# A change to a kernel

A Trainium2 kernel in raw Bass. Each change is traced through the code before it is run; then its result is given, and at the end why.

## The inputs

From the reference program:

~~~python
D_MODEL = 1024
BATCH = 1
SEQ = 128
DEPTH = 2
DEC_BATCH = 1
DEC_SEQ = 512
PAST_LEN = 128
GRID_W = 64
D_CONV = 512
CONV_WIDTH = 31
N_HEADS = 4
HEAD_DIM = 64
V_DIM = 2 * HEAD_DIM
D_QK = N_HEADS * 2 * HEAD_DIM
D_ATTN = N_HEADS * V_DIM
D_MIX = D_CONV + D_ATTN
D_IN = 2 * D_CONV + 2 * D_QK + D_ATTN
N_EXPERTS = 16
EC_FACTOR = 2
D_EXPERT = 1024
ROPE_BASE = 10000.0
ROPE_AXIS = HEAD_DIM // 2
EPS = 1e-6
Q_BLOCK = 128
kernel_name = "hymba_conformer_diffattn_ec_dit_step"
_drawn_inputs = setup_inputs
def setup_inputs(seed: int = 0) -> dict:
    key = jax.random.key(seed)
    ks = jax.random.split(key, 32)
    def nrm(k, shape, scale):
        return jax.random.normal(k, shape, jnp.float32) * scale
    gain = lambda k, shape: 1.0 + nrm(k, shape, 0.01)
    return {
        "x_prompt": nrm(ks[0], (BATCH, SEQ, D_MODEL), 1.0),
        "x_sample": nrm(ks[1], (DEC_BATCH, DEC_SEQ, D_MODEL), 1.0),
        "c": nrm(ks[2], (DEC_BATCH, D_MODEL), 1.0),
        "cache_k": nrm(ks[3], (DEC_BATCH, DEPTH, PAST_LEN, N_HEADS, 2, HEAD_DIM), 1.0),
        "cache_v": nrm(ks[4], (DEC_BATCH, DEPTH, PAST_LEN, N_HEADS, V_DIM), 1.0),
        "c_ctx": nrm(ks[5], (D_MODEL,), 1.0),
        "norm1_g": gain(ks[6], (DEPTH, D_MODEL)),
        "w_mod": nrm(ks[7], (DEPTH, D_MODEL, 6 * D_MODEL), 0.5 * D_MODEL ** -0.5),
        "b_mod": nrm(ks[8], (DEPTH, 6 * D_MODEL), 0.02),
        "w_in": nrm(ks[9], (DEPTH, D_MODEL, D_IN), D_MODEL ** -0.5),
        "conv_w": nrm(ks[10], (DEPTH, CONV_WIDTH, D_CONV), CONV_WIDTH ** -0.5),
        "conv_b": nrm(ks[11], (DEPTH, D_CONV), 0.02),
        "conv_ln_g": gain(ks[12], (DEPTH, D_CONV)),
        "conv_ln_b": nrm(ks[13], (DEPTH, D_CONV), 0.02),
        "lambda_q1": nrm(ks[14], (DEPTH, HEAD_DIM), 0.1),
        "lambda_k1": nrm(ks[15], (DEPTH, HEAD_DIM), 0.1),
        "lambda_q2": nrm(ks[16], (DEPTH, HEAD_DIM), 0.1),
        "lambda_k2": nrm(ks[17], (DEPTH, HEAD_DIM), 0.1),
        "subln_g": gain(ks[18], (DEPTH, V_DIM)),
        "w_out": nrm(ks[19], (DEPTH, D_MIX, D_MODEL), D_MIX ** -0.5),
        "norm2_g": gain(ks[20], (DEPTH, D_MODEL)),
        "w_router": nrm(ks[21], (DEPTH, D_MODEL, N_EXPERTS), D_MODEL ** -0.5),
        "w_gate": nrm(ks[22], (DEPTH, N_EXPERTS, D_MODEL, D_EXPERT), D_MODEL ** -0.5),
        "w_up": nrm(ks[23], (DEPTH, N_EXPERTS, D_MODEL, D_EXPERT), D_MODEL ** -0.5),
        "w_down": nrm(ks[24], (DEPTH, N_EXPERTS, D_EXPERT, D_MODEL), D_EXPERT ** -0.5),
        "final_norm_g": gain(ks[25], (D_MODEL,)),
    }
def setup_inputs(seed=0):
    import zlib
    import numpy as np
    out = dict(_drawn_inputs(seed))
    spreads = {}
    factors = {'norm1_g': 5.74,
     'conv_b': 6.766,
     'conv_ln_g': 8.0,
     'conv_ln_b': 8.0,
     'lambda_k2': 2.717,
     'subln_g': 8.0,
     'norm2_g': 6.4,
     'final_norm_g': 5.554}
    for name, (base, spread) in spreads.items():
        noise = np.random.default_rng([zlib.crc32(name.encode()), seed]).standard_normal(out[name].shape)
        drawn = base * np.exp(spread * noise) if base else spread * noise
        out[name] = __import__('jax').numpy.asarray(drawn.astype(out[name].dtype))
    for name, factor in factors.items():
        out[name] = (out[name] * factor).astype(out[name].dtype)
    return out
~~~

## The kernel

This version passes the check below. Parts that the changes do not touch are left out, as marked.

~~~python
import math
from contextlib import ExitStack
import numpy as np
import concourse.bass as bass
from concourse import mybir
D = 1024
DEPTH = 2
N_CTX, N_LAT, PAST = 128, 512, 128
N_TOK = N_CTX + N_LAT
H, HD = 4, 64
VD = 2 * HD
D_CONV, TAPS = 512, 31
# ... lines 13 to 15 left out
CAP_CTX, CAP_LAT = 2 * N_CTX // EXPERTS, 2 * N_LAT // EXPERTS
CAP = CAP_LAT + CAP_CTX
EPS = 1e-6
P = 128
KD = D // P
TILES = N_TOK // P
CH = D_CONV // P
HALO = TAPS // 2
U_LEN = HALO + N_CTX + HALO + N_LAT + HALO
C_LEN = N_CTX + HALO + N_LAT
LAT0 = N_CTX + HALO
# ... lines 27 to 30 left out
MOD_ORDER = (0, 1, 2, 3, 4, 5, 10, 11, 6, 7, 8, 9)
MOD_FIRST = 4
BLK = BANK // P
# ... lines 34 to 43 left out
MOD_LIST = ([(0, m) for m in MOD_ORDER] + [(1, m) for m in MOD_ORDER[:MOD_FIRST]],
            [(1, m) for m in MOD_ORDER[MOD_FIRST:]])
MOD_EARLY = (MOD_FIRST, 0)
MOD_BLOCK = 8
MOD_GROUP = 4
MOD_COLS = 2 * MOD_GROUP
ATT = TILES * H
OUT_TILES = (1, 2, 3, 4, 0)
C_BMOD, C_N1, C_N2, C_CB, C_LG, C_LB, C_SUB, C_ALL = 0, 48, 56, 64, 68, 72, 76, 77
class Signal:
    def __init__(self, sem, per_layer, unit=1):
        self.sem, self.per_layer, self.unit = sem, per_layer, unit
    def at(self, layer, n):
        return self.sem, (n + layer * self.per_layer) * self.unit
def build(nc, x_prompt, x_sample, c, cache_k, cache_v, c_ctx, norm1_g, w_mod, b_mod, w_in, conv_w, conv_b,
          conv_ln_g, conv_ln_b, lambda_q1, lambda_k1, lambda_q2, lambda_k2, subln_g, w_out, norm2_g,
          w_router, w_gate, w_up, w_down, final_norm_g, rope_cos, rope_sin,
          y_prompt, y_sample, new_cache_k, new_cache_v):
# ... lines 62 to 66 left out
    with ctx:
        def sb(name, shape, dt=f32):
            return ctx.enter_context(nc.sbuf_tensor(name, shape, dt))
        def signal(name, per_layer=0, unit=1):
            return Signal(ctx.enter_context(nc.semaphore(name)), per_layer, unit)
        x_res = nc.dram_tensor("x_res", (N_TOK, D), f32, kind="Internal").ap()
        x_unit = nc.dram_tensor("x_unit", (N_TOK, D), f32, kind="Internal").ap()
        ring = sb("weight_ring", [P, SLOTS, UNIT])
        free_slots = ring[:, SLOTS - 2:SLOTS, :].rearrange("p s n -> p (s n)")
        mix = sb("mix", [P, KD, N_TOK])
        u_gate = sb("u_gate", [P, CH * U_LEN])
        u = u_gate[:, :].rearrange("p (c n) -> p c n", c=CH)
        gate1 = u_gate[:, 0:2 * D].rearrange("p (v n) -> p v n", v=2)
        qk = sb("qk", [P, 2, H, N_TOK])
        q_t, k_t = qk[:, 0], qk[:, 1]
        qk_flat = qk[:, :, :, :].rearrange("p a h n -> p (a h n)")
        picked = qk_flat[0:CAP, 0:D]
        added = qk_flat[0:CAP, 2 * D:3 * D]
        v_sb = sb("v_sb", [P, TILES * BANK])
        v_tok = v_sb[:, :].rearrange("p (t n) -> p t n", t=TILES)
        h2_t = v_sb[:, 0:D].rearrange("p (k n) -> p k n", k=KD)
        picked_t = v_sb[:, D:D + KD * CAP].rearrange("p (k n) -> p k n", k=KD)
        x_all = qk_flat.rearrange("p (t n) -> p t n", t=TILES)
        mix_flat = mix[:, :, :].rearrange("p k n -> p (k n)")
        hid = mix_flat[:, 0:KD * CAP].rearrange("p (k n) -> p k n", k=KD)
        silu_g = mix_flat[:, KD * CAP:2 * KD * CAP].rearrange("p (b n) -> p b n", b=2)
        result_t = mix_flat[:, 2 * KD * CAP:3 * KD * CAP].rearrange("p (k n) -> p k n", k=KD)
        x_tile = sb("x_tile", [P, 2, D])
        x_norm = sb("x_norm", [P, D])
        conv_tmp = sb("conv_tmp", [P, 2, C_LEN])
        key_rows = x_tile[:, 1, 0:BANK]
# ... lines 98 to 100 left out
        prob = free_slots[:, o:o + 4 * N_TOK].rearrange("p (b c n) -> p b c n", b=2, c=2)
        a_row = free_slots[:, o + 4 * N_TOK:o + 6 * N_TOK].rearrange("p (b n) -> p b n", b=2)
        a_col = free_slots[:, o + 6 * N_TOK:o + 7 * N_TOK]
        conv_rstd = rope_tmp[:, 0:2, :].rearrange("p b n -> p (b n)")[:, 0:C_LEN]
        gate2_cols = free_slots[:, o + 7 * N_TOK:o + 7 * N_TOK + KD * CAP].rearrange("p (k n) -> p k n", k=KD)
        assert o + 7 * N_TOK + KD * CAP <= 2 * UNIT
# ... lines 107 to 112 left out
        gate2 = sb("gate2", [CAP, D])
# ... lines 114 to 127 left out
        mod_rows = x_tile[:, 0, 0:BANK]
# ... lines 129 to 134 left out
        scale1 = sb("scale1", [P, DEPTH, KD, 2])
        scale2 = sb("scale2", [P, KD, 2])
        ssq = sb("ssq", [P, TILES + 1])
        mean_sq = sb("mean_sq", [P, TILES + 1])
        rstd = sb("rstd", [P, TILES + 1])
# ... lines 140 to 151 left out
        pick_space = qk_flat[0:EXPERTS, 4 * D:4 * D + N_TOK + 3 * CAP]
        aff_t = pick_space[:, 0:N_TOK]
        top_v = pick_space[:, N_TOK:N_TOK + CAP]
        top_f = pick_space[:, N_TOK + CAP:N_TOK + 2 * CAP]
        top_i = pick_space[:, N_TOK + 2 * CAP:N_TOK + 3 * CAP].bitcast(u32)
        row_idx = sb("row_idx", [CAP, EXPERTS], u32)
        gsel = sb("gsel", [CAP, EXPERTS])
        ps = ctx.enter_context(nc.psum_tensor("ps", [P, 8, BANK], f32))
# ... lines 160 to 175 left out
        expert_loaded = [signal(f"expert_loaded{i}", EXPERTS, 16) for i in range(6)]
        expert_used = signal("expert_used", 6 * EXPERTS)
        mod_rows_done = signal("mod_rows_done", len(MOD_LIST[0]))
        mod_rows_copied = signal("mod_rows_copied", len(MOD_LIST[0]) // MOD_GROUP)
        mod_cols_done = signal("mod_cols_done", len(MOD_LIST[0]) // MOD_GROUP)
        mod1_ready = signal("mod1_ready", 1)
# ... lines 182 to 190 stand in the diff
        h_hi_ready = signal("h_hi_ready", TILES)
        halo_zero = signal("halo_zero", 1)
        proj_done = signal("proj_done", BLOCKS)
        proj_copied = signal("proj_copied", BLOCKS)
        glu_ready = signal("glu_ready", CH)
        rope_ready = signal("rope_ready", 2)
# ... lines 197 to 255 left out
        y_ready = signal("y_ready")
        y_stored = signal("y_stored", unit=16)
# ... lines 258 to 260 left out
        def halves(bank):
            return ps[:, bank, 0:BLK * CAP].rearrange("p (f n) -> p f n", f=BLK)
        def score_rows(s):
            at = 3 * (s % 2) * BANK
            flat = ps[:, :, :].rearrange("p b n -> p (b n)")
            if s < H:
                return flat[:, at:at + 4 * BANK].rearrange("p (m n) -> p m n", m=2)[:, :, 0:N_CTX]
            return flat[:, at:at + 2 * MAP_STEP].rearrange("p (m n) -> p m n", m=2)[:, :, 0:N_TOK]
        def tokens(t):
            return slice(t * P, (t + 1) * P)
# ... lines 271 to 286 left out
        def _(sp):
            def rows8(w):
                return w.rearrange("(k p) n -> p k n", p=P)
            def proj_unit(l, i):
                sp.dma_start(ring[:, PROJ_SLOTS[l][i % 2], :].rearrange("p (k n) -> p k n", k=KD),
                             rows8(w_in[l])[:, :, PROJ_ORDER[i] * BANK:(PROJ_ORDER[i] + 1) * BANK])\
                  .then_inc(proj_loaded[i % 2].sem, 16)
            def mod_unit(l, u):
                layer, m = MOD_LIST[l][u]
                sp.dma_start(ring[:, mod_slot(l, u), :].rearrange("p (k n) -> p k n", k=KD),
                             rows8(w_mod[layer])[:, :, m * BANK:(m + 1) * BANK])\
                  .then_inc(mod_loaded[mod_slot(l, u)].sem, 16)
            def out_unit(l, half):
                sp.dma_start(ring[:, OUT_SLOTS[l][half], :].rearrange("p (k n) -> p k n", k=KD // 2),
# ... lines 301 to 304 left out
            def expert_unit(l, e, i):
                sp.dma_start(ring[:, UNIT_SLOTS[l][i], :].rearrange("p (k n) -> p k n", k=KD // 2), expert_src(l, e, i))\
                  .then_inc(expert_loaded[i].sem, 16)
            sp.dma_start(cond_rows[0:KD, :], c_ctx.rearrange("(k p) -> k p", p=P)).then_inc(cond_loaded.sem, 16)
            sp.dma_start(cond_rows[KD:2 * KD, :], c[0].rearrange("(k p) -> k p", p=P)).then_inc(cond_loaded.sem, 16)
            for l in range(DEPTH):
# ... lines 311 to 313 left out
                for i in range(2):
                    if l == 0:
                        sp.wait_ge(*mod_rows_done.at(l, i + 1))
                    else:
                        sp.wait_ge(*expert_used.at(l - 1, 6 * (EXPERTS - 1) + i + 1))
                    proj_unit(l, i)
                for u in range(first, first + 2):
                    if l == 0:
# ... lines 322 to 327 stand in the diff
                    proj_unit(l, i)
                for n in range(MOD_BLOCK, BLOCKS):
                    u = mod_at(l, n)
                    if u is not None and u + 2 < units:
                        sp.wait_ge(*mod_rows_done.at(l, u + 1))
                        mod_unit(l, u + 2)
                    if n == 3 * BLK - 1:
                        sp.wait_ge(*proj_done.at(l, n + 1))
                        proj_unit(l, 4)
                    if n == 4 * BLK - 1:
                        sp.wait_ge(*proj_done.at(l, n + 1))
                        out_unit(l, 0)
                sp.wait_ge(*proj_done.at(l, BLOCKS))
                out_unit(l, 1)
                for i in range(6):
                    if i < 2:
                        sp.wait_ge(*mod_rows_done.at(l, units - 1 + i))
                    elif i == 2:
                        sp.wait_ge(*pv_done.at(l, ATT))
                        sp.wait_ge(*gates_transposed.at(l, 2))
                        sp.wait_ge(*conv_out_ready.at(l, 1))
                    elif i == 4:
                        sp.wait_ge(*out_lo_used.at(l, 1))
                    elif i == 5:
                        sp.wait_ge(*out_done.at(l, TILES))
                    expert_unit(l, 0, i)
                with sp.Fori(1, EXPERTS) as e:
# ... lines 355 to 360 stand in the diff
            pe.wait_ge(*cond_loaded.at(0, 2))
            nc.tensor.transpose(ps[:, 0, 0:2 * KD], cond_rows, ident[0:2 * KD, 0:2 * KD])\
              .then_inc(setup_transposed.sem, 1)
            pe.wait_ge(*rows_loaded.at(0, 8))
            for l in range(DEPTH):
                nc.tensor.transpose(ps[:, 7, l * TAPS * CH:(l + 1) * TAPS * CH], conv_rows[:, l, :],
# ... lines 367 to 377 left out
            def modulation_rows(l, u):
                pe.wait_ge(mod_loaded[mod_slot(l, u)].sem, 16 * mod_loads(l, u))
                g = u % MOD_GROUP
                if g == 0 and l + u > 0:
                    pe.wait_ge(*mod_rows_copied.at(l, u // MOD_GROUP))
                w = ring[:, mod_slot(l, u), :].rearrange("p (k n) -> p k n", k=KD)
                at = MOD_COLS - 2 - 2 * g
                for k in range(KD):
                    c = k % 4
                    last = nc.tensor.matmul(ps[c * STRIP:(c + 1) * STRIP, 6, :], cond_silu[:, k, at:at + STRIP],
                                            w[:, k, :], start=(k < 4 and g == 0),
                                            stop=(k >= 4 and g == MOD_GROUP - 1))
                last.then_inc(mod_rows_done.sem, 1)
            def modulation_cols(l, group):
# ... lines 392 to 396 left out
                last.then_inc(mod_cols_done.sem, 1)
            def block_modulation(l, n):
                u = mod_at(l, n - 1)
                if u is not None and u % MOD_GROUP == MOD_GROUP - 1:
                    modulation_cols(l, u // MOD_GROUP)
# ... lines 402 to 404 left out
            def transpose_x(l, t):
                pe.wait_ge(*x_norm_ready.at(l, t + 1))
                if t >= 3:
                    pe.wait_ge(*h_lo_ready.at(l, t - 2))
                    pe.wait_ge(*h_hi_ready.at(l, t - 2))
                for k in range(KD):
                    last = nc.tensor.transpose(ps[:, 2 * (t % 3) + k // 4, tokens(k % 4)],
                                               x_all[:, t, tokens(k)], ident[:])
                last.then_inc(x_transposed.sem, 1)
            for l in range(DEPTH):
                if l == 0:
                    pe.wait_ge(*par_ready.at(0, 1))
                for u in range(MOD_EARLY[l]):
                    modulation_rows(l, u)
                    if u == 1:
                        for t in range(3):
                            transpose_x(l, t)
                if MOD_EARLY[l]:
# ... lines 423 to 437 stand in the diff
                                mix[:, k, cols], start=(k == 0), stop=(k == KD - 1))
                    last.then_inc(proj_done.sem, 1)
                    block_modulation(l, n)
                def conv_means():
                    pe.wait_ge(*conv_ready.at(l, CH))
                    if l == 0:
                        pe.wait_ge(*past_copied.at(0, 1))
                    for c0, c1, bank in ((LAT0, C_LEN, 1), (0, N_CTX, 3)):
                        for j in range(CH):
                            last = nc.tensor.matmul(ps[:, bank, 0:c1 - c0], ones[:], acc[:, j, c0:c1],
                                                    start=(j == 0), stop=(j == CH - 1))
                    last.then_inc(mean_ready.sem, 1)
                def conv_squares():
                    for j in range(CH):
# ... lines 452 to 454 left out
                        for c0, c1, bank in ((LAT0, C_LEN, 5), (0, N_CTX, 3)):
                            last = nc.tensor.matmul(ps[:, bank, 0:c1 - c0], ones[:], conv_tmp[:, j % 2, c0:c1],
# ... lines 457 to 475 left out
                pe.wait_ge(*mod_rows_copied.at(l, len(MOD_LIST[l]) // MOD_GROUP))
                for h in range(H):
                    last = nc.tensor.transpose(ps[:, 6, tokens(h)], k_t[:, h, 0:N_CTX], ident[:])
# ... lines 479 to 482 left out
                def scores(s):
# ... lines 484 to 488 left out
                    dst = score_rows(s)
                    if t == 0:
                        for m in range(2):
                            last = nc.tensor.matmul(dst[:, m, :], q[m], k[m][:, 0:N_CTX], start=True, stop=True)
                    else:
                        past = [past_k_t[m * HD:(m + 1) * HD, l, h, :] for m in range(2)]
                        nc.tensor.matmul(dst[:, 1, 0:P], q[1], k[1][:, N_CTX:2 * P], start=True, stop=True)\
                          .then_inc(shared_bank_done.sem, 1)
                        nc.tensor.matmul(dst[:, 0, 0:N_LAT], q[0], k[0][:, N_CTX:N_TOK], start=True, stop=True)
                        nc.tensor.matmul(dst[:, 1, P:N_LAT], q[1], k[1][:, 2 * P:N_TOK], start=True, stop=True)
                        nc.tensor.matmul(dst[:, 1, N_LAT:N_TOK], q[1], past[1], start=True, stop=True)
                        pe.wait_ge(*shared_bank_done.at(l, s - H + 1))
                        last = nc.tensor.matmul(dst[:, 0, N_LAT:N_TOK], q[0], past[0], start=True, stop=True)
                    last.then_inc(scores_done.sem, 1)
                def transposes(s):
# ... lines 504 to 506 left out
                    for j in range(1 if s < H else TILES):
                        if j == 4:
                            pe.wait_ge(*o_copied.at(l, s))
                        dst = ps[:, 6, tokens(j)] if j < 4 else ps[:, 7, 0:P]
                        last = nc.tensor.transpose(dst, a_row[:, s % 2, tokens(j)], ident[:])
# ... lines 512 to 681 left out
        def _(act):
            for src, at in ((b_mod, C_BMOD), (norm1_g, C_N1), (norm2_g, C_N2), (conv_b, C_CB),
# ... lines 684 to 693 left out
            def copy_mod_rows(l, group):
                act.wait_ge(*mod_rows_done.at(l, (group + 1) * MOD_GROUP))
                if l + group > 0:
                    act.wait_ge(*mod_cols_done.at(l, group))
                nc.scalar.activation(mod_rows, ps[:, 6, :], ACT.Copy).then_inc(mod_rows_copied.sem, 1)
            def block_mod_rows(l, n):
                u = mod_at(l, n)
# ... lines 701 to 706 stand in the diff
                        act.wait_ge(*mod1_ready.at(l, 1))
                    for k in range(4, KD):
                        last = nc.scalar.activation(mix[:, k, tokens(t)], ps[:, 2 * (t % 3) + 1, tokens(k - 4)],
# ... lines 710 to 724 stand in the diff
                for n, (i, b) in enumerate(BLOCK_LIST):
                    lat, con = ps[:, 2 * (n % 3), :], ps[:, 2 * (n % 3) + 1, 0:N_CTX]
                    act.wait_ge(*proj_done.at(l, n + 1))
                    if i == 0:
                        if b == 0:
                            act.wait_ge(*halo_zero.at(l, 1))
                        nc.scalar.activation(u[:, b, HALO + LAT0:HALO + LAT0 + N_LAT], lat, ACT.Copy)
                        last = nc.scalar.activation(u[:, b, HALO:HALO + N_CTX], con, ACT.Copy)
                    elif i == 1:
# ... lines 734 to 736 left out
                        last = nc.scalar.activation(conv_tmp[:, b % 2, 0:N_CTX], con, ACT.Sigmoid)
                    else:
                        dst, scale = (k_t, 1.0) if i == 2 else (q_t, HD ** -0.5)
                        nc.scalar.activation(dst[:, b, N_CTX:N_TOK], lat, ACT.Copy, scale=scale)
                        last = nc.scalar.activation(dst[:, b, 0:N_CTX], con, ACT.Copy, scale=scale)
                    last.then_inc(proj_copied.sem, 1)
                    block_mod_rows(l, n)
                def square_conv():
                    for j in range(CH):
# ... lines 746 to 748 left out
                        for c0, c1 in ((0, N_CTX), (LAT0, C_LEN)):
                            last = nc.scalar.activation(conv_tmp[:, j % 2, c0:c1], acc[:, j, c0:c1], ACT.Square)
                        last.then_inc(squared.sem, 1)
                def conv_std():
                    act.wait_ge(*square_used.at(l, CH))
                    act.wait_ge(*rope_ready.at(l, 2))
                    for c0, c1, bank in ((LAT0, C_LEN, 5), (0, N_CTX, 3)):
                        last = nc.scalar.activation(conv_rstd[:, c0:c1], ps[:, bank, 0:c1 - c0], ACT.Sqrt,
# ... lines 757 to 777 left out
                def conv_out():
                    for j in range(CH):
                        act.wait_ge(*conv_normed.at(l, j + 1))
                        for cols, src in ((slice(0, N_CTX), slice(0, N_CTX)), (slice(N_CTX, N_TOK), slice(LAT0, C_LEN))):
                            last = nc.scalar.activation(mix[:, j, cols], acc[:, j, src], ACT.Silu,
# ... lines 783 to 785 left out
                def exps(s):
                    t, b = s // H, s % 2
                    n = N_TOK if t > 0 else N_CTX
                    act.wait_ge(*neg_m_ready.at(l, s + 1))
                    for m in range(2):
                        last = nc.scalar.activation(prob[:, b, m, 0:n], score_rows(s)[:, m, :], ACT.Exp,
                                                    bias=neg_m[:, b, m:m + 1], accum_out=row_sum[:, b, m:m + 1])
# ... lines 793 to 800 left out
                for s in range(ATT):
                    n = N_TOK if s >= H else N_CTX
# ... lines 803 to 823 left out
                def unit_rows(i):
# ... lines 825 to 828 left out
                    nc.scalar.activation(x_norm[:], x_tile[:, i % 2, :], ACT.Square,
                                         accum_out=ssq[:, TILES:TILES + 1]).then_inc(ssq2_ready.sem, 1)
                    act.wait_ge(*rstd2_ready.at(l, i + 1))
                    nc.scalar.activation(x_norm[:], x_tile[:, i % 2, :], ACT.Copy, scale=rstd[:, TILES:TILES + 1])\
# ... lines 833 to 844 left out
                def router_exp(i):
                    act.wait_ge(*r_max_ready.at(l, i + 1))
                    nc.scalar.activation(r_exp[:], ps[:, 6, 0:EXPERTS], ACT.Exp, bias=r_max[:],
                                         accum_out=r_sum[:]).then_inc(r_exp_ready.sem, 1)
# ... lines 849 to 858 left out
                with act.Fori(0, EXPERTS) as e:
# ... lines 860 to 864 left out
                    for half in range(2):
                        if half == 0:
                            act.wait_ge(*result_lo_done.at(l, e + 1))
                        else:
                            act.wait_ge(*expert_used.at(l, e * 6 + 6))
                        nc.scalar.activation(result_t[:, half * BLK:(half + 1) * BLK, :], halves(4 + half), ACT.Copy)\
# ... lines 871 to 884 stand in the diff
            steps = [0]
            def step(ins):
                ins.then_inc(dve_step.sem, 1)
                steps[0] += 1
                return steps[0]
            def own(n):
                dve.wait_ge(dve_step.sem, n)
            def setup_columns():
                dve.wait_ge(*consts_ready.at(0, 2))
                nc.vector.tensor_reduce(pair_sum[:], ident[:].rearrange("p (c n) -> p n c", c=4)[:, 0:MOD_COLS, :], AX, ALU.add)
# ... lines 895 to 900 left out
            def setup_lambda():
                dve.wait_ge(*misc_loaded.at(0, 4 * DEPTH + 3 * DEPTH + 2))
                own(step(nc.vector.tensor_tensor(lam_prod, lam_rows[:, :, 0:4:2, :], lam_rows[:, :, 1:4:2, :], ALU.mult)))
                nc.vector.tensor_reduce(lam_e[:], lam_prod, AX, ALU.add).then_inc(lam_summed.sem, 1)
# ... lines 905 to 910 left out
            def setup_constants():
                dve.wait_ge(*lam_exped.at(0, 1))
                for l in range(DEPTH):
                    nc.vector.tensor_scalar(neg_lam[:, l:l + 1], lam_e[:, l, 1:2], lam_e[:, l, 0:1], -lam_init[l],
                                            ALU.subtract, ALU.add)
                    last = nc.vector.tensor_scalar(sub_cols[:, l:l + 1], par_cols[:, l, C_SUB:C_SUB + 1],
                                                   1.0 - lam_init[l], None, ALU.mult)
                last.then_inc(setup_copied.sem, 1)
            setup_columns()
            for l in range(DEPTH):
                def take_mod(at, layer, units):
                    lo, n = units[0] * BLK, len(units) * BLK
                    g, shape = at % MOD_GROUP, [P, len(units), BLK, 2]
                    col = MOD_COLS * BLK * (at // MOD_GROUP)
                    bias = par_cols[:, layer, C_BMOD + lo:C_BMOD + lo + n].rearrange("p (g b) -> p g b", b=BLK)
                    src = ps[:, 7, col:col + MOD_COLS * BLK].rearrange("p (b g v) -> p g b v", b=BLK, v=2)
                    dst = mod[:, layer, lo:lo + n, :].rearrange("p (g b) v -> p g b v", b=BLK)
                    return nc.vector.tensor_tensor(dst, src[:, g:g + len(units)], bias.unsqueeze(3).to_broadcast(shape),
                                                   ALU.add)
                def gain(dst, layer, q, at):
# ... lines 931 to 949 stand in the diff
                        last = nc.vector.tensor_scalar(mix[:, k, tokens(t)], ps[:, 2 * (t % 3), tokens(k)],
# ... lines 951 to 956 stand in the diff
                    dve.wait_ge(*proj_copied.at(l, block_no(1, b) + 1))
                    for ucol, col, n in ((HALO, 0, N_CTX), (HALO + LAT0, LAT0, N_LAT)):
                        dst = u[:, b, ucol:ucol + n]
                        last = nc.vector.tensor_tensor(dst, dst, conv_tmp[:, b % 2, col:col + n], ALU.mult)
                    last.then_inc(glu_ready.sem, 1)
                done = [0] * CH
                def taps(chunks, t0, t1):
                    for t in range(t0, t1):
                        for j in chunks:
                            w = conv_cols[:, l, t * CH + j:t * CH + j + 1]
                            src = u[:, j, t:t + C_LEN]
                            if t == 0:
                                dve.wait_ge(*glu_ready.at(l, j + 1))
                                ins = nc.vector.tensor_scalar(acc[:, j, :], src, w,
                                                              par_cols[:, l, C_CB + j:C_CB + j + 1],
                                                              ALU.mult, ALU.add)
                            else:
                                own(done[j])
                                ins = nc.vector.scalar_tensor_tensor(acc[:, j, :], src, w, acc[:, j, :],
                                                                     ALU.mult, ALU.add)
                            if t == TAPS - 1:
                                ins.then_inc(conv_ready.sem, 1)
                            else:
                                done[j] = step(ins)
                def rotate(i):
                    x = (k_t, q_t)[i][:, :, N_CTX:N_TOK]
# ... lines 983 to 985 left out
                    own(step(last))
                    nc.vector.tensor_tensor(x, x, cos_sb[:].unsqueeze(1).to_broadcast([P, H, N_LAT]), ALU.mult)
                    own(step(nc.vector.tensor_tensor(rope_tmp, rope_tmp,
                                                     sin_sb[:].unsqueeze(1).to_broadcast([P, H, N_LAT]), ALU.mult)))
                    nc.vector.tensor_tensor(x, x, rope_tmp, ALU.add).then_inc(rope_ready.sem, 1)
# ... lines 991 to 1003 left out
                for j in range(CH):
                    for c0, c1, bank in ((LAT0, C_LEN, 1), (0, N_CTX, 3)):
                        last = nc.vector.scalar_tensor_tensor(acc[:, j, c0:c1], ps[:, bank, 0:c1 - c0], -1.0 / D_CONV,
                                                              acc[:, j, c0:c1], ALU.mult, ALU.add)
# ... lines 1008 to 1011 left out
                for c0, c1 in ((0, N_CTX), (LAT0, C_LEN)):
                    last = nc.vector.reciprocal(conv_rstd[:, c0:c1], conv_rstd[:, c0:c1])
                own(step(last))
                for j in range(CH):
                    for c0, c1 in ((0, N_CTX), (LAT0, C_LEN)):
                        last = nc.vector.tensor_tensor(acc[:, j, c0:c1], acc[:, j, c0:c1], conv_rstd[:, c0:c1], ALU.mult)
                    last.then_inc(conv_normed.sem, 1)
                first, units = MOD_EARLY[l], len(MOD_LIST[l])
                dve.wait_ge(*mod_cols_done.at(l, units // MOD_GROUP))
                take_mod(first, l, MOD_ORDER[4:6])
                take_mod(first + 2, l, MOD_ORDER[6:8])
                own(step(take_mod(first + 4, l, MOD_ORDER[8:12])))
                if l + 1 < DEPTH:
                    own(step(take_mod(first + 8, l + 1, MOD_ORDER[:MOD_FIRST])))
                    gain(scale1[:, l + 1], l + 1, 1, C_N1).then_inc(mod1_ready.sem, 1)
                own(step(gain(scale2[:], l, 4, C_N2)))
                for dst, q, src in ((shift2_x, 3, mod[:, l]), (scale2_x, 0, scale2)):
                    cols = src[:, q * KD:(q + 1) * KD, :]
                    nc.vector.tensor_copy(dst[:, :, 0:CAP_LAT], cols[:, :, 1:2].to_broadcast([P, KD, CAP_LAT]))
                    last = nc.vector.tensor_copy(dst[:, :, CAP_LAT:CAP],
                                                 cols[:, :, 0:1].to_broadcast([P, KD, CAP_CTX]))
# ... lines 1033 to 1043 left out
                def o_norm(t):
                    b = t % 2
                    own(step(nc.vector.tensor_tensor(o_sq[:], o_tok[:, b], o_tok[:, b], ALU.mult)))
                    own(step(nc.vector.tensor_reduce(o_ss[:, b, :], o_sq[:], AX, ALU.add)))
                    nc.vector.tensor_scalar(o_ss[:, b, :], o_ss[:, b, :], 1.0 / VD, EPS, ALU.mult, ALU.add)\
                      .then_inc(o_mean_sq_ready.sem, 1)
                def o_scale(t):
                    b = t % 2
                    dve.wait_ge(*o_rstd_ready.at(l, t + 1))
                    nc.vector.tensor_tensor(o_tok[:, b], o_tok[:, b],
                                            o_rstd[:, b, :].unsqueeze(2).to_broadcast([P, H, VD]), ALU.mult)\
                      .then_inc(o_normed.sem, 1)
                def take_o(s):
                    dve.wait_ge(*pv_done.at(l, s + 1))
                    nc.vector.tensor_scalar(o_tok[:, (s // H) % 2, s % H, :], ps[:, 7, tokens(1)],
                                            row_r[:, s % 3, 0:1], None, ALU.mult)\
# ... lines 1060 to 1065 left out
                for s in range(ATT):
                    b = s % 2
                    n = N_TOK if s >= H else N_CTX
                    dve.wait_ge(*probs_ready.at(l, s + 1))
                    own(step(nc.vector.reciprocal(row_r[:, s % 3, :], row_sum[:, b, :])))
                    own(step(nc.vector.scalar_tensor_tensor(row_c[:, b:b + 1], row_sum[:, b, 0:1], neg_lam[:, l:l + 1],
                                                            row_r[:, s % 3, 1:2], ALU.mult, ALU.mult)))
                    nc.vector.scalar_tensor_tensor(a_row[:, b, 0:n], prob[:, b, 1, 0:n], row_c[:, b:b + 1],
                                                   prob[:, b, 0, 0:n], ALU.mult, ALU.add)\
# ... lines 1075 to 1085 left out
                out_tmp = conv_tmp[:, :, :].rearrange("p b n -> p (b n)")[:, 0:D]
                def x2(i):
# ... lines 1088 to 1092 left out
                    own(step(nc.vector.tensor_tensor(out_tmp, y, gate1[:, vec(OUT_TILES[i]), :], ALU.mult)))
                    dve.wait_ge(*x_loaded[b].at(l, i // 2 + 1))
                    nc.vector.tensor_tensor(x_tile[:, b, :], x_tile[:, b, :], out_tmp, ALU.add)\
                      .then_inc(x2_ready.sem, 1)
                def mean_square(i):
                    dve.wait_ge(*ssq2_ready.at(l, i + 1))
                    nc.vector.tensor_scalar(mean_sq[:, TILES:TILES + 1], ssq[:, TILES:TILES + 1], 1.0 / D, EPS,
                                            ALU.mult, ALU.add).then_inc(mean_sq2_ready.sem, 1)
                def h2_lo(i):
# ... lines 1102 to 1105 left out
                    for k in range(4):
                        last = nc.vector.tensor_scalar(h2_t[:, k, :], ps[:, 4, tokens(k)], scale2[:, k, v:v + 1],
                                                       mod[:, l, 3 * KD + k, v:v + 1], ALU.mult, ALU.add)
# ... lines 1109 to 1113 left out
                def affinity(i):
                    dve.wait_ge(*r_exp_ready.at(l, i + 1))
                    own(step(nc.vector.reciprocal(r_sum[:], r_sum[:])))
                    nc.vector.tensor_scalar(aff[:], r_exp[:], r_sum[:], None, ALU.mult).then_inc(aff_ready.sem, 1)
# ... lines 1118 to 1122 left out
                def top_rounds(cols, at, rounds, n):
                    left = aff_t[:, cols]
                    for r in rounds:
                        i = at + 8 * r
                        own(step(nc.vector.max(top_v[:, i:i + 8], left)))
                        found = nc.vector.max_index(top_i[:, i:i + 8], top_v[:, i:i + 8], left)
                        if r + 1 == n:
                            own(step(found))
                        else:
                            own(step(nc.vector.match_replace(left, top_v[:, i:i + 8], left, -1.0)))
                def top_latent(r0, r1):
                    top_rounds(slice(N_CTX, N_TOK), 0, range(r0, r1), CAP_LAT // 8)
# ... lines 1135 to 1161 left out
                top_rounds(slice(0, N_CTX), CAP_LAT, range(CAP_CTX // 8), CAP_CTX // 8)
                own(step(nc.vector.tensor_copy(top_f, top_i)))
                nc.vector.tensor_scalar_add(top_f[:, 0:CAP_LAT], top_f[:, 0:CAP_LAT], float(N_CTX))\
# ... lines 1165 to 1169 left out
                def modulate_picked(e):
                    dve.wait_ge(*picked_transposed.at(l, e + 1))
                    dst = picked_t.rearrange("p (a k) n -> p a k n", a=2)
# ... lines 1173 to 1175 left out
                    nc.vector.tensor_tensor(dst, src, sc, ALU.mult).then_inc(picked_scaled.sem, 1)
                    dve.wait_ge(*picked_scaled.at(l, e + 1))
                    nc.vector.tensor_tensor(dst, dst, sh, ALU.add).then_inc(picked_ready.sem, 1)
                def gated_hidden(e):
                    for half in range(2):
                        dve.wait_ge(*expert_used.at(l, e * 6 + 4))
                        dve.wait_ge(*silu_ready.at(l, e * 2 + half + 1))
                        nc.vector.tensor_tensor(hid[:, half * BLK:(half + 1) * BLK, :],
                                                silu_g[:, half, :].rearrange("p (f n) -> p f n", f=BLK),
                                                halves(2 + half), ALU.mult).then_inc(hid_ready.sem, 1)
                def gated_result(e):
                    dve.wait_ge(*result_back.at(l, e + 1))
                    dve.wait_ge(*residual_written[0].at(l, e + 3))
                    nc.vector.scalar_tensor_tensor(added, ps[0:CAP, 6:8, :].rearrange("p b n -> p (b n)"),
                                                   gsel[:, bass.ds(e, 1)], gate2[:], ALU.mult, ALU.mult)\
                      .then_inc(result_taken.sem, 1)
                modulate_picked(0)
                with dve.Fori(0, EXPERTS) as e:
                    gated_hidden(e)
# ... lines 1195 to 1206 stand in the diff
        def _(pool):
            steps = [0]
            def step(ins):
                ins.then_inc(pool_step.sem, 1)
                steps[0] += 1
                return steps[0]
            def own(n):
                pool.wait_ge(pool_step.sem, n)
            def inv_sqrt(dst, src, ready):
                nc.gpsimd.tensor_tensor(dst, src, neg_half[:, 0:src.shape[1]], ALU.pow).then_inc(ready.sem, 1)
            nc.gpsimd.memset(eps[:], EPS)
            nc.gpsimd.memset(neg_half[:], -0.5)
            own(step(nc.gpsimd.memset(ident[:], 0.0)))
# ... lines 1220 to 1223 left out
            def load_x(dst, l, t, loaded):
                src = input_rows(t) if l == 0 else x_res[tokens(t), :]
                pool.dma_start(dst, src).then_inc(loaded.sem, 16)
# ... lines 1227 to 1233 left out
                    pool.dma_start(past_v[:, l, :], cache_v[0, l].rearrange("t h d -> t (h d)"))\
                        .then_inc(misc_loaded.sem, 16)
                    pool.dma_start(router[:, l], w_router[l].rearrange("(k p) e -> p k e", p=P))\
                        .then_inc(misc_loaded.sem, 16)
                pool.dma_start(cos_sb[:], rope_cos).then_inc(misc_loaded.sem, 16)
                pool.dma_start(sin_sb[:], rope_sin).then_inc(misc_loaded.sem, 16)
# ... lines 1240 to 1247 stand in the diff
                if l == 0:
                    load_misc()
                pool.wait_ge(*mod_cols_done.at(l, len(MOD_LIST[l]) // MOD_GROUP))
                load_x(x_tile[:, 0, :], l, OUT_TILES[0], x_loaded[0])
                pool.wait_ge(*cache_stored.at(l, 2))
                load_x(x_tile[:, 1, :], l, OUT_TILES[1], x_loaded[1])
                def o_inv_sqrt(t):
                    pool.wait_ge(*o_mean_sq_ready.at(l, t + 1))
                    inv_sqrt(o_rstd[:, t % 2, :], o_ss[:, t % 2, :], o_rstd_ready)
                for t in range(TILES):
                    o_inv_sqrt(t)
                for i in range(TILES):
                    b = i % 2
                    pool.wait_ge(*x2_ready.at(l, i + 1))
                    pool.dma_start(x_res[tokens(OUT_TILES[i]), :], x_tile[:, b, :])\
                        .then_inc(residual_written[b].sem, 16)
                    pool.wait_ge(*mean_sq2_ready.at(l, i + 1))
                    inv_sqrt(rstd[:, TILES:TILES + 1], mean_sq[:, TILES:TILES + 1], rstd2_ready)
                    if i + 2 < TILES:
                        pool.wait_ge(*residual_written[b].at(l, i // 2 + 1))
                        pool.wait_ge(*unit_row_ready.at(l, i + 1))
                        load_x(x_tile[:, b, :], l, OUT_TILES[i + 2], x_loaded[b])
# ... lines 1270 to 1280 left out
                if l == DEPTH - 1:
                    pool.dma_start(h2_t.rearrange("p k n -> p (k n)"),
                                   final_norm_g.rearrange("(a n) -> a n", a=1).to_broadcast([P, D]))\
# ... lines 1284 to 1286 left out
                for e in range(EXPERTS):
                    pool.wait_ge(*residual_written[0].at(l, 3 + e))
                    pool.wait_ge(*result_taken.at(l, e + 2))
                    nc.gpsimd.indirect_dma_start(
                        out=x_res, out_offset=bass.IndirectOffsetOnAxis(ap=row_idx[:, e:e + 1], axis=0),
                        in_=added, in_offset=None, compute_op=ALU.add)\
                      .then_inc(residual_written[0].sem, 16)
                    if e + 2 <= EXPERTS:
                        gather(e + 2)
# ... lines 1296 to 1303 stand in the diff
_OUTS = [((1, N_CTX, D), 'float32'), ((1, N_LAT, D), 'float32'), ((1, DEPTH, N_CTX, H, 2, HD), 'float32'),
         ((1, DEPTH, N_CTX, H, VD), 'float32')]
def rope_constants():
    t = np.arange(N_LAT)
    inv = np.float32(ROPE_BASE) ** (-np.arange(0, ROPE_AXIS, 2, dtype=np.float32) / np.float32(ROPE_AXIS))
    p = np.arange(P)
    pos = np.where((p[:, None] % HD) < ROPE_AXIS, (t // GRID_W)[None, :], (t % GRID_W)[None, :]).astype(np.float32)
# ... lines 1311 to 1331 left out
~~~

## The check

Each version is built for the chip and then run in the instruction-level simulator with its race detector on. The run must end, and the outputs must be finite and agree with the reference within bounds. A version can fail by a data race, a semaphore race, a deadlock, NaN or inf, wrong values, a read of memory that it has not written, or a refusal by the build. The simulator fills memory that was never written with NaN and refuses most reads of bytes that still belong to an earlier tile.

## Change 1, to the kernel above

~~~diff
--- before.py
+++ after.py
@@ -182,9 +182,9 @@
         mod2_ready = signal("mod2_ready", 1)
         tile_loaded = [signal(f"tile_loaded{t}", 1, 16) for t in range(TILES)]
         x_loaded = [signal(f"x_loaded{b}", 3 - b, 16) for b in range(2)]
-        ssq_ready = signal("ssq_ready", 1)
-        mean_sq_ready = signal("mean_sq_ready", 1)
-        rstd_ready = signal("rstd_ready", 1)
+        ssq_ready = signal("ssq_ready", TILES)
+        mean_sq_ready = signal("mean_sq_ready", TILES)
+        rstd_ready = signal("rstd_ready", TILES)
         x_norm_ready = signal("x_norm_ready", TILES)
         x_transposed = signal("x_transposed", TILES)
         h_lo_ready = signal("h_lo_ready", TILES)
@@ -322,6 +322,8 @@
                         sp.wait_ge(*mod_rows_done.at(l, u - 1))
                     else:
                         sp.wait_ge(*expert_used.at(l - 1, 6 * (EXPERTS - 1) + 5 + u))
+                        for t in range(TILES):
+                            sp.wait_ge(*tile_loaded[t].at(l, 1))
                     mod_unit(l, u)
                 for i in range(2, 4):
                     sp.wait_ge(*proj_done.at(l, block_no(i - 2, BLK - 1) + 1))
@@ -355,6 +357,11 @@
                     for i in range(6):
                         sp.wait_ge(*expert_used.at(l, e * 6 + (i - 5)))
                         expert_unit(l, e, i)
+            for t in range(TILES):
+                sp.wait_ge(*y_ready.at(0, t + 1))
+                dst = y_prompt[0] if t == 0 else y_sample[0, (t - 1) * P:t * P, :]
+                sp.dma_start(dst, x_all[:, t, :]).then_inc(y_stored.sem, 16)
+            sp.wait_ge(*y_stored.at(0, TILES))
         @block.tensor
         def _(pe):
             pe.wait_ge(*consts_ready.at(0, 2))
@@ -423,15 +430,18 @@
                     modulation_cols(l, 0)
                 for t in range(3 if MOD_EARLY[l] else 0, TILES):
                     transpose_x(l, t)
-                pe.wait_ge(*h_lo_ready.at(l, TILES))
-                pe.wait_ge(*h_hi_ready.at(l, TILES))
+                pe.wait_ge(*h_lo_ready.at(l, TILES - 1))
+                pe.wait_ge(*h_hi_ready.at(l, TILES - 1))
                 for n, (i, b) in enumerate(BLOCK_LIST):
                     if b == 0:
                         pe.wait_ge(*proj_loaded[i % 2].at(l, i // 2 + 1))
                     w = ring[:, PROJ_SLOTS[l][i % 2], :].rearrange("p (k n) -> p k n", k=KD)
                     if n >= 3:
                         pe.wait_ge(*proj_copied.at(l, n - 2))
-                    for bank, cols in ((0, slice(N_CTX, N_TOK)), (1, slice(0, N_CTX))):
+                    for bank, cols in ((1, slice(0, N_CTX)), (0, slice(N_CTX, N_TOK))):
+                        if n == 0 and bank == 0:
+                            pe.wait_ge(*h_lo_ready.at(l, TILES))
+                            pe.wait_ge(*h_hi_ready.at(l, TILES))
                         for k in range(KD):
                             last = nc.tensor.matmul(
                                 ps[:, 2 * (n % 3) + bank, 0:cols.stop - cols.start], w[:, k, tokens(b)],
@@ -701,6 +711,12 @@
                 if u is not None and u % MOD_GROUP == MOD_GROUP - 1:
                     copy_mod_rows(l, u // MOD_GROUP)
             for l in range(DEPTH):
+                def square_tile(t):
+                    act.wait_ge(*tile_loaded[t].at(l, 1))
+                    if t > 0:
+                        act.wait_ge(*ssq_ready.at(l, t))
+                    nc.scalar.activation(x_tile[:, 1, :], x_all[:, t, :], ACT.Square, accum_out=ssq[:, t:t + 1])\
+                      .then_inc(ssq_ready.sem, 1)
                 def h_hi(t):
                     act.wait_ge(*x_transposed.at(l, t + 1))
                     if t == 0:
@@ -710,15 +726,19 @@
                                                     ACT.Identity, scale=scale1[:, l, k, vec(t):vec(t) + 1],
                                                     bias=mod[:, l, k, vec(t):vec(t) + 1])
                     last.then_inc(h_hi_ready.sem, 1)
-                for t in range(TILES):
-                    act.wait_ge(*tile_loaded[t].at(l, 1))
-                    last = nc.scalar.activation(mix_flat[:, t * D:(t + 1) * D], x_all[:, t, :], ACT.Square,
-                                               accum_out=ssq[:, t:t + 1])
-                last.then_inc(ssq_ready.sem, 1)
                 if MOD_EARLY[l]:
+                    for t in range(TILES):
+                        square_tile(t)
                     copy_mod_rows(l, 0)
-                for t in range(TILES):
-                    h_hi(t)
+                    for t in range(TILES):
+                        h_hi(t)
+                else:
+                    for t in range(3):
+                        square_tile(t)
+                    for t in range(TILES):
+                        h_hi(t)
+                        if t + 3 < TILES:
+                            square_tile(t + 3)
                 if l == 0:
                     act.wait_ge(*lam_summed.at(0, 1))
                     nc.scalar.activation(lam_e[:], lam_e[:], ACT.Exp).then_inc(lam_exped.sem, 1)
@@ -871,14 +891,10 @@
                           .then_inc(result_copied.sem, 1)
             for t in range(TILES):
                 act.wait_ge(*tile_loaded[t].at(DEPTH, 1))
-                last = nc.scalar.activation(mix_flat[:, t * D:(t + 1) * D], x_all[:, t, :], ACT.Square,
-                                               accum_out=ssq[:, t:t + 1])
-            last.then_inc(ssq_ready.sem, 1)
-            for t in range(TILES):
-                act.wait_ge(*y_ready.at(0, t + 1))
-                dst = y_prompt[0] if t == 0 else y_sample[0, (t - 1) * P:t * P, :]
-                act.dma_start(dst, x_all[:, t, :]).then_inc(y_stored.sem, 16)
-            act.wait_ge(*y_stored.at(0, TILES))
+                if t > 0:
+                    act.wait_ge(*ssq_ready.at(DEPTH, t))
+                nc.scalar.activation(x_tile[:, 1, :], x_all[:, t, :], ACT.Square, accum_out=ssq[:, t:t + 1])\
+                  .then_inc(ssq_ready.sem, 1)
             act.wait_ge(*cache_stored.at(DEPTH - 1, 2))
         @block.vector
         def _(dve):
@@ -931,19 +947,15 @@
                     g = par_cols[:, layer, at:at + KD].unsqueeze(2).to_broadcast([P, KD, 2])
                     return nc.vector.scalar_tensor_tensor(dst, mod[:, layer, q * KD:(q + 1) * KD, :], 1.0, g,
                                                           ALU.add, ALU.mult)
-                dve.wait_ge(*ssq_ready.at(l, 1))
-                nc.vector.tensor_scalar(mean_sq[:, 0:TILES], ssq[:, 0:TILES], 1.0 / D, EPS,
-                                        ALU.mult, ALU.add).then_inc(mean_sq_ready.sem, 1)
-                dve.wait_ge(*rstd_ready.at(l, 1))
-                for t in range(TILES):
+                def tile_mean_square(t):
+                    dve.wait_ge(*ssq_ready.at(l, t + 1))
+                    nc.vector.tensor_scalar(mean_sq[:, t:t + 1], ssq[:, t:t + 1], 1.0 / D, EPS,
+                                            ALU.mult, ALU.add).then_inc(mean_sq_ready.sem, 1)
+                def normalise(t):
+                    dve.wait_ge(*rstd_ready.at(l, t + 1))
                     nc.vector.tensor_scalar(x_all[:, t, :], x_all[:, t, :], rstd[:, t:t + 1], None, ALU.mult)\
                       .then_inc(x_norm_ready.sem, 1)
-                if l == 0:
-                    dve.wait_ge(*mod_cols_done.at(0, MOD_FIRST // MOD_GROUP))
-                    own(step(take_mod(0, 0, MOD_ORDER[:MOD_FIRST])))
-                    gain(scale1[:, 0], 0, 1, C_N1).then_inc(mod1_ready.sem, 1)
-                dve.wait_ge(*mod1_ready.at(l, 1))
-                for t in range(TILES):
+                def h_lo(t):
                     dve.wait_ge(*x_transposed.at(l, t + 1))
                     v = vec(t)
                     for k in range(4):
@@ -951,6 +963,23 @@
                                                        scale1[:, l, k, v:v + 1], mod[:, l, k, v:v + 1],
                                                        ALU.mult, ALU.add)
                     last.then_inc(h_lo_ready.sem, 1)
+                if l > 0:
+                    dve.wait_ge(*mod1_ready.at(l, 1))
+                tile_mean_square(0)
+                for t in range(TILES):
+                    if t + 1 < TILES:
+                        tile_mean_square(t + 1)
+                    normalise(t)
+                    if l > 0 and t > 0:
+                        h_lo(t - 1)
+                if l == 0:
+                    dve.wait_ge(*mod_cols_done.at(0, MOD_FIRST // MOD_GROUP))
+                    own(step(take_mod(0, 0, MOD_ORDER[:MOD_FIRST])))
+                    gain(scale1[:, 0], 0, 1, C_N1).then_inc(mod1_ready.sem, 1)
+                    dve.wait_ge(*mod1_ready.at(l, 1))
+                    for t in range(TILES - 1):
+                        h_lo(t)
+                h_lo(TILES - 1)
                 if l == 0:
                     setup_lambda()
                 def glu(b):
@@ -1195,12 +1224,16 @@
                     modulate_picked(e + 1)
                     gated_result(e)
             gain_rows = h2_t.rearrange("p k n -> p (k n)")
-            dve.wait_ge(*ssq_ready.at(DEPTH, 1))
-            nc.vector.tensor_scalar(mean_sq[:, 0:TILES], ssq[:, 0:TILES], 1.0 / D, EPS, ALU.mult, ALU.add)\
-              .then_inc(mean_sq_ready.sem, 1)
+            def last_mean_square(t):
+                dve.wait_ge(*ssq_ready.at(DEPTH, t + 1))
+                nc.vector.tensor_scalar(mean_sq[:, t:t + 1], ssq[:, t:t + 1], 1.0 / D, EPS, ALU.mult, ALU.add)\
+                  .then_inc(mean_sq_ready.sem, 1)
             dve.wait_ge(*gain_loaded.at(0, 1))
-            dve.wait_ge(*rstd_ready.at(DEPTH, 1))
+            last_mean_square(0)
             for t in range(TILES):
+                if t + 1 < TILES:
+                    last_mean_square(t + 1)
+                dve.wait_ge(*rstd_ready.at(DEPTH, t + 1))
                 nc.vector.scalar_tensor_tensor(x_all[:, t, :], x_all[:, t, :], rstd[:, t:t + 1], gain_rows,
                                                ALU.mult, ALU.mult).then_inc(y_ready.sem, 1)
         @block.gpsimd
@@ -1240,8 +1273,9 @@
             for l in range(DEPTH):
                 for t in range(TILES):
                     load_x(x_all[:, t, :], l, t, tile_loaded[t])
-                pool.wait_ge(*mean_sq_ready.at(l, 1))
-                inv_sqrt(rstd[:, 0:TILES], mean_sq[:, 0:TILES], rstd_ready)
+                for t in range(TILES):
+                    pool.wait_ge(*mean_sq_ready.at(l, t + 1))
+                    inv_sqrt(rstd[:, t:t + 1], mean_sq[:, t:t + 1], rstd_ready)
                 for at in (0, HALO + N_CTX, U_LEN - HALO):
                     last = nc.gpsimd.memset(u[:, :, at:at + HALO], 0.0)
                 last.then_inc(halo_zero.sem, 1)
@@ -1296,8 +1330,9 @@
                 pool.wait_ge(*residual_written[0].at(l, 3 + EXPERTS))
             for t in range(TILES):
                 load_x(x_all[:, t, :], DEPTH, t, tile_loaded[t])
-            pool.wait_ge(*mean_sq_ready.at(DEPTH, 1))
-            inv_sqrt(rstd[:, 0:TILES], mean_sq[:, 0:TILES], rstd_ready)
+            for t in range(TILES):
+                pool.wait_ge(*mean_sq_ready.at(DEPTH, t + 1))
+                inv_sqrt(rstd[:, t:t + 1], mean_sq[:, t:t + 1], rstd_ready)
 _INS = ['x_prompt', 'x_sample', 'c', 'cache_k', 'cache_v', 'c_ctx', 'norm1_g', 'w_mod', 'b_mod', 'w_in', 'conv_w',
         'conv_b', 'conv_ln_g', 'conv_ln_b', 'lambda_q1', 'lambda_k1', 'lambda_q2', 'lambda_k2', 'subln_g', 'w_out',
         'norm2_g', 'w_router', 'w_gate', 'w_up', 'w_down', 'final_norm_g']
~~~

### Trace

1. The diff in order.
   - `ssq_ready`, `mean_sq_ready` and `rstd_ready` go from 1 to TILES (5) per layer.
   - SP in layer 1 waits `tile_loaded[t]` before `mod_unit`. At the end SP, not ACT, stores the five y tiles.
   - PE waits for only four tiles before block 0, runs the context half (bank 1) first, and waits for the fifth tile before the latent half (bank 0).
   - ACT squares tile by tile into `x_tile[:, 1, :]` instead of `mix_flat`. In layer 1 squares interleave with `h_hi`. The final squares change the same way.
   - DVE does mean square, normalise and `h_lo` per tile, interleaved in layer 1. The final norm is per tile too.
   - Pool does `inv_sqrt` one column at a time, in all three passes.

2. Counts. `at(l, n)` gives n + 5l. ACT alone increments `ssq_ready`: layer 0 reaches 5, layer 1 reaches 10, the final pass 15. The waits are `at(l, t + 1)` on DVE, so 1..5, 6..10, 11..15, and ACT's own `at(l, t)` for t > 0. DVE alone increments `mean_sq_ready` and Pool alone `rstd_ready`, once per tile each. Every consumer uses t + 1, and the final pass uses DEPTH = 2, offset 10. Each of the three passes makes five increments, so no count is short.

3. Can the pipeline of layer 1 lock up? By hand:
   - ACT issues squares 0, 1, 2. DVE does mean(0), mean(1), normalise(0). PE transposes tile 0.
   - DVE t=1: mean(2), normalise(1), `h_lo(0)`. ACT: `h_hi(0)`, then square 3.
   - DVE t=2: mean(3) needs square 3, hence `h_hi(0)`, hence the transpose of tile 0, which needed only normalise(0). Then normalise(2), `h_lo(1)`.
   - DVE t=3: mean(4) needs square 4, after `h_hi(1)`, after the transpose of tile 1 and so normalise(1). Then normalise(3), `h_lo(2)`.
   - PE tile 3 waits `h_lo_ready.at(l, 1)` and `h_hi_ready.at(l, 1)`, both tile 0. DVE t=4: normalise(4), `h_lo(3)`.
   - PE tile 4 waits for two tiles done. The trailing `h_lo(4)` and ACT's `h_hi(4)` then finish.
   Pool follows mean order 0..4, which DVE emits in that order. There is no cycle.

4. Layer 0. ACT issues all five squares before `copy_mod_rows(0, 0)`. DVE normalises all five without waiting on transposes, then waits `mod_cols_done`. PE at u == 1 waits for three normalised tiles and continues to u = 3 and `modulation_cols`. ACT's row copy needs four PE rows, and PE's columns presumably need that copy. DVE then increments `mod1_ready` and runs `h_lo(0..3)`, `h_lo(4)`. PE's tiles 3 and 4 wait on tiles 0 and 1. Pool's load of the remaining constants follows five `mean_sq_ready`, reached without those constants. This closes.

5. `mod1_ready` in layer 1: `at(1, 1)` is 2. The second increment is the `gain(scale1[:, l + 1], ...)` that DVE issues in the middle of layer 0. The early wait at the top of layer 1 can therefore be met, and it orders the scale values before `h_lo`.

6. Does block 0 hit a bank still being read? Transposes use banks `2 * (t % 3) + k // 4`: tile 3 uses 0 and 1, tile 4 uses 2 and 3. The context half of n = 0 writes bank 1. The Trainium skill's PSUM page makes two engines in one bank and quadrant at once an error, so tile 3's `h_hi` must be finished. `h_hi_ready.at(l, TILES - 1)` is 4, tiles 0..3, so it is. Tile 4's readers meanwhile use banks 2 and 3. Bank 0, then blocks 1 and 2, come after the full wait. The operand `mix[:, k, 0:128]` is tile 0's columns, complete. The concurrent writes go to `tokens(4)`, columns 512..639, which are disjoint. The `start` flag is per half and per bank, so swapping halves changes no accumulation.

7. Does `x_tile[:, 1, :]` still hold something live? Within a layer its later users are `key_rows` and the load for `OUT_TILES[1]`, which waits `cache_stored.at(l, 2)`. Both come after the projections, so after all squares. From the layer before, its last printed readers are ACT's own `unit_rows(3)` and Pool's store for i = 3 with `residual_written[1]`. The loop waits on that semaphore only for i + 2 < 5, so not for i = 3; its last wait, if any, stands in the left-out lines. The square itself follows `tile_loaded`, whose load follows `residual_written[0]` at 3 + EXPERTS. An accumulating gather/scatter over `x_res` needs every row stored first, but the line for the odd buffer is unseen; no printed line shows a failure here. Setup aliases in the left-out declarations are likewise unseen.

8. Consecutive squares overwrite one scratch row. `act.wait_ge(*ssq_ready.at(l, t))` orders each after its predecessor's completion, and the values are discarded. `ssq[:, t:t + 1]` columns are distinct. Rewriting column t in layer 1 follows the layer-0 reader through `mean_sq_ready`, `rstd_ready` and everything later.

9. `mix_flat` loses its first writer of the layer. `h_lo` and `h_hi` now write `mix` first. Their chain is `x_transposed`, `x_norm_ready`, `rstd_ready`, `mean_sq_ready`, `ssq_ready`, `tile_loaded`, and Pool's wait on the last expert's residual. The expert scratch `hid`, `silu_g`, `result_t` in `mix` is consumed before that residual can be written. Bytes read by PE are all written by the h functions: four k each, five tiles.

10. In-place normalise of `x_all[:, t, :]` follows `rstd_ready` for that t, which needs square t complete; PE reads only after `x_norm_ready`. Q and K are copied over `x_all` only after `proj_done`, which needs all transposes and hence all squares.

11. SP's added wait: `tile_loaded[t].at(1, 1)` is 32. Those loads depend on layer 0's experts, whose weights SP queued already in its loop. PE's first layer-1 blocks need projections 0 and 1, issued before this wait. No cycle; the third load of each tile comes after layer 1's experts.

12. Final stores: SP waits `y_ready` 1..5, issues five DMAs of 16 each, and waits 80, which is `at(0, 5)`. ACT is then free to square while SP stores. DVE's final loop takes mean(t + 1) before `rstd_ready` t, which Pool can serve. Scaling tile t follows its square; `gain_loaded` still precedes the first use. ACT keeps its `cache_stored` wait.

13. Operands: Pool's `pow` with a [128, 1] column uses `neg_half[:, 0:1]`, all in SBUF, and the `TILES:TILES + 1` column already has that shape. `scale` and `accum_out` columns are single fp32 values.

14. Weighing: no printed line yields a cycle, a miscount or an unordered access. The riskiest new access is PE's early write of bank 1, closed by `h_hi_ready.at(l, TILES - 1)`. Some doubt stays with the reuse of `x_tile[:, 1, :]` against unseen aliases. The forecast is a pass.

Verdict before the run: it passes the check (chance of passing: 86 in 100).

### Result

The version passed the check. It also gave the right result on a Trainium2 chip.

## Why change 1 passed

A near version failed with a data race:

~~~text
PsumBankConflict: PSUM bank conflict (core 0): Activation READ(ps) and the earlier PE WRITE(ps) both use PSUM bank 1, partitions 0-31, and nothing orders them: the earlier instruction is PE instruction #87 and engine Activation is only synchronized with PE instructions through #73.
Prior Instruction I-365 :  PE Matmult out=[dt.float32@ps_set+512:[[4096, 128], [1, 128]]] in=[dt.float32@mix_set+3200:[[5120, 128], [1, 128]], dt.float32@weight_ring_set+2560:[[24576, 128], [1, 128]]] start_tensor_calc=False stop_tensor_calc=False tile_size=(128, 128) tile_position=(0, 0) 
[cut]
~~~

From that version to this one:

~~~diff
--- before.py
+++ after.py
@@ -431,6 +431,6 @@
                 for t in range(3 if MOD_EARLY[l] else 0, TILES):
                     transpose_x(l, t)
-                pe.wait_ge(*h_lo_ready.at(l, 1))
-                pe.wait_ge(*h_hi_ready.at(l, 1))
+                pe.wait_ge(*h_lo_ready.at(l, TILES - 1))
+                pe.wait_ge(*h_hi_ready.at(l, TILES - 1))
                 for n, (i, b) in enumerate(BLOCK_LIST):
                     if b == 0:
~~~

The weak point is PE's early start on block 0. Its context half now runs first and writes `ps[:, 2 * (n % 3) + bank, ...]` with n = 0 and bank = 1, which is PSUM bank 1. `transpose_x` puts tile t in banks `2 * (t % 3) + k // 4`, so tiles 0 and 3 both use banks 0 and 1, and ACT's `h_hi` reads `ps[:, 2 * (t % 3) + 1, ...]`, bank 1, for both.

Data alone needs only tile 0, whose columns `slice(0, N_CTX)` the half multiplies. The bank needs tile 3 drained as well. `pe.wait_ge(*h_hi_ready.at(l, TILES - 1))` waits for four increments, tiles 0 to 3, and so covers it. Tile 4 sits in banks 2 and 3 and may still be read.

The near version waited for `h_lo_ready.at(l, 1)` and `h_hi_ready.at(l, 1)`, tile 0 only. Its message names an Activation READ and an earlier PE matmul WRITE on bank 1 with nothing ordering them; the matmul reads `mix` with 128 columns, the context half. The read is likely `h_hi(3)`, whose instruction is cut from the message.

The deciding rule is the PSUM page's: two engines may not be in one bank and quadrant at once. Before the change, PE waited for all TILES first.

The trace in hindsight. The forecast was right. Step 6 decided it: bank 1 belongs to tile 3, count 4 covers tiles 0 to 3, and tile 4 uses banks 2 and 3. The near run confirms that this wait carries the case. 

Step 4's "presumably", about `modulation_cols`, rested on left-out lines, as did step 7's doubt over the last store from `x_tile[:, 1, :]` and the unseen aliases. The pass settles these for the checker, and the correct chip run found no harm from them.

To carry over. When a matmul is moved ahead of the last tiles' evacuation, check not only the tiles whose data it reads but every tile whose transposes rotate through the PSUM bank it writes.
